# A change to a kernel

A Trainium2 kernel in raw Bass. Each change is traced through the code before it is run; then its result is given, and at the end why.

## The inputs

From the reference program:

~~~python
D_MODEL = 1024
BATCH = 1
SEQ = 512
DEPTH = 2
GRID_W = 64
CTX_LEN = 256
HEAD_DIM = 64
D_MIX = D_MODEL
A_HEADS = D_MIX // (2 * HEAD_DIM)
A_DIM = A_HEADS * HEAD_DIM
B_Q_HEADS = D_MIX // (2 * HEAD_DIM)
B_KV_HEADS = max(1, B_Q_HEADS // 4)
B_Q_DIM = B_Q_HEADS * HEAD_DIM
B_KV_DIM = B_KV_HEADS * HEAD_DIM
C_HEADS = D_MIX // HEAD_DIM
C_DIM = C_HEADS * HEAD_DIM
EVEN_SPLITS = (3 * A_DIM, A_DIM, A_HEADS, A_HEADS, A_HEADS, A_HEADS, B_Q_DIM, B_KV_DIM, B_KV_DIM)
IN_EVEN = sum(EVEN_SPLITS)
IN_ODD = 3 * C_DIM
SHORT_CONV = 3
DELTA_CHUNK = 64
Q_BLOCK = 128
NA_ROWS_MAX = 8
NA_COLS = 16
ROPE_THETA = 10000.0
N_EXPERTS = 16
EXPERT_FF = D_MODEL
EC_CAPACITY = 2
N_EVEN = (DEPTH + 1) // 2
N_ODD = DEPTH // 2
EPS = 1e-6
F32 = jnp.float32
kernel_name = 'hybrid_deltanet_gqa_natten_ecmoe_dit'
~~~

The reference program's inputs, by name, type and shape:

~~~text
x: float32 [1, 512, 1024]
c: float32 [1, 1024]
ctx: float32 [1, 256, 1024]
c_ctx: float32 [1024]
ada_w: float32 [2, 1024, 6144]
ada_b: float32 [2, 6144]
ln1_g: float32 [2, 1024]
ln2_g: float32 [2, 1024]
even_w_in: float32 [1, 1024, 2848]
even_conv_w: float32 [1, 3, 1536]
even_a_log: float32 [1, 2, 8]
even_dt_bias: float32 [1, 2, 8]
even_out_norm_g: float32 [1, 64]
even_q_norm_g: float32 [1, 64]
even_k_norm_g: float32 [1, 64]
even_w_out: float32 [1, 1024, 1024]
odd_w_in: float32 [1, 1024, 3072]
odd_rpb: float32 [1, 16, 15, 31]
odd_w_out: float32 [1, 1024, 1024]
router_w: float32 [2, 1024, 16]
expert_w_gate: float32 [2, 16, 1024, 1024]
expert_w_up: float32 [2, 16, 1024, 1024]
expert_w_down: float32 [2, 16, 1024, 1024]
final_norm_g: float32 [1024]
~~~

## The kernel

This version passes the check below. Parts that the changes do not touch are left out, as marked.

~~~python
from contextlib import ExitStack
import numpy as np
import concourse.bass as bass
from concourse import mybir
from concourse.alu_op_type import AluOpType as ALU
ACT = mybir.ActivationFunctionType
AX = mybir.AxisListType.X
F32 = mybir.dt.float32
P = 128
D = 1024
KT = D // P
CTX, LAT = 256, 512
# ... lines 13 to 18 left out
NE = 16
# ... lines 20 to 99 left out
        self.eng, self.sem, self.count = eng, sem, 0
# ... lines 101 to 110 left out
def bc(ap, shape):
    return ap.broadcast_to(shape)
def build(nc, t, out):
    ctx = ExitStack()
    with ctx:
        def sb(name, words):
            return ctx.enter_context(nc.sbuf_tensor(name + "_sb", [P, words], F32))
        def sem(name):
            return ctx.enter_context(nc.semaphore(name))
        ps = ctx.enter_context(nc.psum_tensor("ps", [P, 8, 512], F32))
        hs = sb("h", NT * D)
        H = hs[:, :].rearrange("p (t d) -> p t d", t=NT)
# ... lines 123 to 130 left out
        sT_t = sb("sT", KT * 32)
        sT = sT_t[:, :].rearrange("p (k m) -> p k m", k=KT)
# ... lines 133 to 138 left out
        EPSC, ONE = eps_t[:, 0:1], eps_t[:, 1:2]
        WORK = 53028 - NT * D - RING * D - 321 - 4 * D - 192 - 256 - 32 - 64 - 32 - 2 - 1536
        rows_sb = sb("modrows", 3 * 512)
        work = sb("work", WORK)
        def region(first, words, pattern=None, **kw):
            assert first + words <= WORK, (first, words, WORK)
            ap = work[:, first:first + words]
            return ap.rearrange(pattern, **kw) if pattern else ap
        gb_rows = nc.dram_tensor("gb_rows", [32, TOK], F32, kind="Internal").ap()
        xm_rows = nc.dram_tensor("xm_rows", [TOK, D], F32, kind="Internal").ap()
        hl_rows = nc.dram_tensor("hl_rows", [LAT, D], F32, kind="Internal").ap()
        hc_rows = nc.dram_tensor("hc_rows", [CTX, D], F32, kind="Internal").ap()
        attn_rows = nc.dram_tensor("attn_rows", [2 * NT, P, AH * P], F32, kind="Internal").ap()
        mask_rows = nc.dram_tensor("mask_rows", [2 * NT, P, AH * P], F32, kind="Internal").ap()
        beta_rows = nc.dram_tensor("beta_rows", [2 * NT, P, AH * P], F32, kind="Internal").ap()
        w_land = [sem(f"w_land{s}") for s in range(RING)]
        w_free = sem("w_free")
        stream = []
        def add(kind, *args):
            stream.append((kind, args))
            return len(stream) - 1
        def landed(pe, u):
            pe.wait_ge(w_land[u % RING], 16 * (u // RING + 1 + (3 * NPAIR if u >= U_MOE[0] else 0)))
            return ring[:, u % RING, :]
        small_in = sem("small_in")
# ... lines 164 to 170 stand in the diff
        modT_mm = sem("modT_mm")
        modT_ok = sem("modT_ok")
        gate_mm = sem("gate_mm")
        gate_ok = sem("gate_ok")
        dve_step = sem("dve_step")
        rows_t = rows_sb
        ROWS = rows_t[:, :].rearrange("p (r n) -> p r n", r=3)
        SEL = region(31100, 8 * P, "p (s m) -> p s m", s=8)
        GROW = region(28360, 512)
        cT = region(24000, 2 * KT)
        cT_e = region(24020, 2 * KT)
        def LB(l):
            return l
        def ada_unit(l, n):
            r, k = n // 16, n % 16 // 2
            i = MODROWS[r][n % 2]
            return t["ada_w"][l, k * P:(k + 1) * P, i * D:(i + 1) * D], r, k, i
        def ada_at(l, n):
            return U_GATE0 + n - 16 if l == 0 and n >= 16 else U_ADA[l] + n
        def ada_matmuls(pe, l, n, bank):
            _, r, k, i = ada_unit(l, n)
            w = landed(pe, ada_at(l, n))
            for a in range(2):
                q = 2 * (n % 2) + a
# ... lines 195 to 237 left out
        def ada_finish_dve(dve, l, rows):
            done = 2 * l + rows[0]
            dve.wait_ge(modT_mm, done + 1)
# ... lines 241 to 246 left out
                        last = nc.vector.tensor_copy(dst, src)
            last.then_inc(modT_ok, 1)
            dve.wait_ge(modT_ok, 2 * done + 1)
            dve.wait_ge(small_in, 16 * SMALL_IN)
            for w in rows:
                for v in range(2):
                    last = nc.vector.scalar_tensor_tensor(SCALE[:, l, w, v, :], MOD[:, l, v, 1 + 3 * w, :], 1.0,
                                                          lnT[:, 2 * l + w, :], ALU.add, ALU.mult)
            last.then_inc(modT_ok, 1)
        NORMS = ["n1_0", "n1_1"]
        MODULATED = {"n1_0": 2, "n2_0": 4, "n1_1": 6, "n2_1": 6}
        sq_ok = sem("sq_ok")
        rt_ok = sem("rt_ok")
        rc_ok = sem("rc_ok")
        xn_ok = sem("xn_ok")
        tr_ok = sem("tr_ok")
        am_ok = sem("am_ok")
        ac_ok = sem("ac_ok")
        def before(n):
            done = NORMS.index(n)
            return done, 2 * NT * done, KT * done
        def roots_before(n):
            return (NT + 1) * NORMS.index(n)
        def tiles_before(l):
            return NT + 2 * NT * l
# ... lines 272 to 278 stand in the diff
            lo = min(tiles)
            root_table(act)
            for i, tt in enumerate(tiles):
                ready(act, i)
                if i >= 2:
                    act.wait_ge(sq_ok, tiles0 + i - 1)
                nc.scalar.activation(junk[:, i % 2, :], H[:, tt, :], ACT.Square, accum_out=stat_t[:, tt:tt + 1]) \
                    .then_inc(sq_ok, 1)
                if by_tile:
                    act.wait_ge(sq_ok, tiles0 + i + 1)
                    nc.scalar.activation(stat_t[:, 8 + tt:9 + tt], stat_t[:, tt:tt + 1], ACT.Sqrt, bias=EPSC, scale=1.0 / D) \
# ... lines 290 to 296 stand in the diff
                return
            act.wait_ge(modT_ok, MODULATED[n])
            for k in range(KT):
                act.wait_ge(tr_ok, KT * runs + k + 1)
                nc.scalar.activation(A[:, k, 0:CTX], ps[:, 2 * (k % 2) + 1, 0:CTX], ACT.Identity,
                                     scale=SCALE[:, int(n[-1]), w, 1, k:k + 1], bias=MOD[:, int(n[-1]), 1, 3 * w, k:k + 1]) \
                    .then_inc(ac_ok, 1)
        def norm_rows_dve(dve, n, tiles, xn):
            dve.wait_ge(rt_ok, roots_before(n) + 1)
            nc.vector.reciprocal(stat_t[:, 16 + tiles[0]:16 + NT], stat_t[:, 8 + tiles[0]:8 + NT]).then_inc(rc_ok, 1)
            dve.wait_ge(rc_ok, roots_before(n) + 1)
            for tt in tiles:
                nc.vector.tensor_scalar(xn[:, tt, :], H[:, tt, :], stat_t[:, 16 + tt:17 + tt], None, ALU.mult) \
                    .then_inc(xn_ok, 1)
        def norm_row_dve(dve, n, i, tt, xn):
            dve.wait_ge(rt_ok, roots_before(n) + i + 1)
            nc.vector.reciprocal(stat_t[:, 16 + tt:17 + tt], stat_t[:, 8 + tt:9 + tt]).then_inc(rc_ok, 1)
            dve.wait_ge(rc_ok, roots_before(n) + i + 1)
            nc.vector.tensor_scalar(xn[:, tt, :], H[:, tt, :], stat_t[:, 16 + tt:17 + tt], None, ALU.mult).then_inc(xn_ok, 1)
        def norm_dve(dve, n, w, A, by_column=False):
            runs, tiles0, ctx0 = before(n)
            dve.wait_ge(modT_ok, MODULATED[n])
            for k in range(KT):
                dve.wait_ge(tr_ok, KT * runs + k + 1)
                dst, src = A[:, k, LO:LO + LAT], ps[:, 2 * (k % 2), :]
                if by_column:
                    dst = dst.rearrange("p (c r) -> p r c", r=8)
                    src = src.rearrange("p (r c) -> p r c", r=8)
                nc.vector.tensor_scalar(dst, src, SCALE[:, int(n[-1]), w, 0, k:k + 1], MOD[:, int(n[-1]), 0, 3 * w, k:k + 1],
                                        ALU.mult, ALU.add).then_inc(am_ok, 1)
        def norm_pe(pe, n, tiles, xn, ctx_too):
            runs, tiles0, ctx0 = before(n)
            pe.wait_ge(xn_ok, tiles0 + len(tiles))
            for k in range(KT):
                if k >= 2:
                    pe.wait_ge(am_ok, KT * runs + k - 1)
                    if ctx_too:
                        pe.wait_ge(ac_ok, ctx0 + k - 1)
                for tt in tiles:
# ... lines 336 to 342 stand in the diff
        JUNK = region(13312, 2 * D, "p (b d) -> p b d", b=2)
        QKB = region(7168, NT * 640, "p (t n) -> p t n", t=NT)
        VB = region(11008, NT * P, "p (t n) -> p t n", t=NT)
        ZS = region(11776, NT * 512, "p (t n) -> p t n", t=NT)
        AB = region(14848, NT * 32, "p (t d w h) -> p t d w h", t=NT, d=2, w=2)
        GB = region(15040, NT * 32, "p (t d w h) -> p t d w h", t=NT, d=2, w=2)
        def small(n, words=96):
            return region(15232 + 96 * n, words)
        LA, TMPG, TMPE = small(0), small(1), small(2)
        EG, EK, EGL, GLAST = small(3), small(4), small(5), small(6)
        SS, RS = small(7, 192), region(16096, 104)
        RSUM = RS[:, 0:48]
        NEGM = RS[:, 48:52]
        RINV = RS[:, 56:104]
        QT = region(16200, 4 * TOK, "p (c t) -> p c t", c=4)
        PB = region(19272, 4 * TOK, "p (b e n) -> p b e n", b=2, e=2)
        KTB = region(22344, TOK)
        PT = region(23112, 4 * TOK, "p (b e n) -> p b e n", b=2, e=2)
        RBG = region(26440, 2 * 512, "p (b n) -> p b n", b=2)
        ROPE = region(26184, 256, "p (t w c) -> p t w c", t=LT, w=2)
        RTMP = region(26440, 4 * 320, "p (w n) -> p w n", w=4)
        GAIN = region(27720, 640)
        SQJ = region(28360, 1280, "p (b n) -> p b n", b=2)
        ROWT = region(29640, TOK)
        DTB, ALOG = region(30408, 16), region(30424, 16)
# ... lines 368 to 457 left out
        def gates_logs_dve(dve, step):
            dve.wait_ge(tp_dve, NT)
            dve.wait_ge(qtp_load, 16 * 7)
            nc.vector.tensor_tensor(v4(LA), AB[:, :, :, 0, :],
                                    bc(DTB.rearrange("p (d h) -> p d h", d=2).unsqueeze(1), [P, NT, 2, 8]),
# ... lines 463 to 465 left out
            nc.vector.scalar_tensor_tensor(LA.rearrange("p (t m) -> p t m", t=NT),
                                           LA.rearrange("p (t m) -> p t m", t=NT), -1.0,
                                           bc(ALOG.unsqueeze(1), [P, NT, 16]), ALU.mult, ALU.mult).then_inc(ab_la, 1)
            step(nc.vector.tensor_scalar(v4(TMPG), GB[:, :, :, 1, :], 1.0, None, ALU.add))
            nc.vector.reciprocal(GB[:, :, :, 1, :], v4(TMPG)).then_inc(ab_beta, 1)
        def gates_sums_dve(dve, step):
            dve.wait_ge(g_mm, 1)
            step(nc.vector.tensor_copy(GB[:, :, :, 0, :], v4(ps[:, 7, 0:96])))
            nc.vector.tensor_tensor(v4(GLAST), v4(ps[:, 7, 96:192]), GB[:, :, :, 0, :], ALU.subtract).then_inc(g_diff, 1)
# ... lines 475 to 478 left out
        def gates_logs_act(act):
# ... lines 480 to 487 left out
            nc.scalar.activation(TMPE, TMPE, ACT.Ln, bias=ONE).then_inc(ab_e, 1)
# ... lines 489 to 512 left out
        def bnorm_dve(dve, step):
# ... lines 514 to 521 left out
            for tt in range(NT):
# ... lines 523 to 525 left out
                step(nc.vector.tensor_tensor(x, x, bc(SS[:, 128 + tt * 10:138 + tt * 10].unsqueeze(2), [P, 10, HD]),
# ... lines 527 to 532 left out
                cos, sin = (bc(ROPE[:, tt - CT, w, :].unsqueeze(1), [P, 10, 32]) for w in range(2))
# ... lines 534 to 538 left out
                nc.vector.tensor_tensor(x1, T[0], T[1], ALU.subtract)
# ... lines 540 to 570 left out
        done = 0
        for count in (1, 2, 1, 2, 2, 1, 2, 1, 2, 2, 1, 1, 2, 1, 2, 1):
            MODULATION.append([(1, m) for m in range(done, done + count)])
            done += count
        ROWS_AT = (4, 8, 13, 18)
        SCORES = ps[:, 0:3, :].rearrange("p b n -> p (b n)")
        def gqa_pe(pe):
# ... lines 578 to 629 left out
            def spread(tt):
                pe.wait_ge(gq_rinv, tt + 1)
                pe.wait_ge(gq_ptd, 4 * tt + 4)
                for c in range(4):
                    for e in range(2):
                        i = 8 * tt + 2 * c + e
                        mm = pe.matmul(ps[half(e), 5, c * P:(c + 1) * P], bc(RINV[:, i:i + 1], [P, HD]), IDENT,
# ... lines 637 to 704 left out
        def gqa_act(act):
            def exponentials(n):
                if n >= 2:
                    act.wait_ge(gq_tr, exps(n - 1))
                i, at = 2 * (n % 2), 2 * n
                if short(n):
                    for e in range(2):
                        act.wait_ge(gq_max, at + e + 1)
                        nc.scalar.activation(PB[:, n % 2, e, 0:CTX], ps[:, 2 * e, 0:CTX], ACT.Exp, bias=NEGM[:, i + e:i + e + 1],
                                             accum_out=RSUM[:, at + e:at + e + 1]).then_inc(gq_exp, 1)
                    return
                act.wait_ge(gq_max, at + 1)
                nc.scalar.activation(PB[:, n % 2, 0, 0:512], ps[:, 0, :], ACT.Exp, bias=NEGM[:, i:i + 1],
                                     accum_out=RSUM[:, at:at + 1]).then_inc(gq_exp, 1)
                act.wait_ge(gq_max, at + 2)
                nc.scalar.activation(PB[:, n % 2, 1, :], SCORES[:, TOK:2 * TOK], ACT.Exp, bias=NEGM[:, i + 1:i + 2],
                                     accum_out=RSUM[:, at + 1:at + 2]).then_inc(gq_exp, 1)
                nc.scalar.activation(PB[:, n % 2, 0, 512:TOK], ps[:, 1, 0:256], ACT.Exp, bias=NEGM[:, i:i + 1],
                                     accum_out=RINV[:, at:at + 1]).then_inc(gq_exp, 1)
# ... lines 724 to 844 left out
                    nc.vector.scalar_tensor_tensor(y, x[:, 2:n + 2], CW[:, c, 2:3], y, ALU.mult, ALU.add).then_inc(cv_c, 1)
                if c >= 2:
                    m = c - 2
                    dve.wait_ge(cv_tr, m + 1)
                    nc.vector.tensor_copy(QKVT[:, CT:NT, m * P:(m + 1) * P],
                                          ps[:, 4 + 2 * (m % 2), :].rearrange("p (t n) -> p t n", n=P)).then_inc(cv_outd, 1)
                if c == CONV_TILES - 2:
                    dnorm_sums_dve(dve)
                elif c == CONV_TILES - 1:
                    dnorm_roots_dve(dve, step)
                    dnorm_scale_dve(dve, 0)
                elif c >= CONV_TILES:
                    dnorm_scale_dve(dve, c - CONV_TILES + 1)
        ORDER = [(0, 0), (1, 1), (1, 0), (0, 1), (2, 0), (5, 1), (3, 0), (4, 1), (4, 0), (3, 1), (5, 0), (2, 1)]
        RUNS = [(0, 4), (4, 6), (6, 12)]
        FIRST = 4
        def heads(first, n=P):
            return region(first, 8 * n, "p (h n) -> p h n", h=8)
        WX = ring_t[:, :].rearrange("p (s h n) -> p s h n", s=8, h=8)
        RMS = [region(0, 4096, "p (s h n) -> p s h n", s=4, h=8), WX[:, 4:8]]
        GTS = [H[:, 2:4, 0:512], H[:, 2:4, 0:512], region(19288, 1024, "p (t n) -> p t n", t=2)]
        EBS = [heads(4096), heads(5120), heads(6144), heads(19288)]
        VLO = region(7168, 1024, "p (m n) -> p m n", m=32)
        NB = region(8192, 1024, "p (c r) -> p c r", c=32)
        T64S = [H[:, first:first + 2, 0:512].rearrange("p t (h n) -> p t h n", h=8) for first in (0, 4)] + [
# ... lines 870 to 876 stand in the diff
        ATB = region(5120, 2048, "p (b h n) -> p b h n", b=2, h=8)
        RR, VN = heads(7168, HD), heads(7680, HD)
        KTL = region(10240, 1024, "p (b h n) -> p b h n", b=2, h=8)
        DSS = region(20312, 96 * 3, "p (w n) -> p w n", w=3)
        DSILU = region(20600, 1)
        def DJ(tt):
            return H[:, 2 + 2 * (tt % 2):4 + 2 * (tt % 2), 0:512]
        def RM(g):
            return RMS[g % 2]
        def EB(n):
            return EBS[n % 4]
        def attn(i, h):
            if i < FIRST:
                return H[:, 2 + 2 * (i % 2) + h // 4, h % 4 * P:(h % 4 + 1) * P]
            return ATB[:, i % 2, h, :]
        dn_qk, dn_zero = sem("dn_qk"), sem("dn_zero")
        row_land, tile_out = ([sem(f"{n}{b}") for b in range(4)] for n in ("row_land", "tile_out"))
        tile_in = [sem(f"tile_in{b}") for b in range(2)]
        (dn_e, dn_rb, dn_t, dn_kt, dn_qt, dn_rm, dn_eye, dn_v, dn_wd, dn_lp, dn_la, dn_ld, dn_cp, dn_cd, dn_ktl, dn_ok, dn_ra) = (
            sem("dn_" + n) for n in "e rb t kt qt rm eye v wd lp la ld cp cd ktl ok ra".split())
        GT_, V32_, G64_, VAB_ = range(4)
        def spilled(b, count):
            return 16 * (count + (2 * NT if b in (0, 3) else 0))
        def lp(stage, g, t_, d=1):
# ... lines 901 to 906 left out
        for lo, hi in RUNS:
            for i in range(lo, hi):
                done = [("rr", i)] if i == lo else []
                done += [("vn", i)] if ORDER[i][1] == 0 else []
                done += [("rr", i + 1)] if i + 1 < hi else []
                for key in done + [("s", i)]:
# ... lines 913 to 933 left out
        def g64(g, s):
            if g == 0 or s < 2:
                at = H[:, (2 if g < 2 else 3) + s, 0:512]
            else:
                at = region(4096 + 512 * (s - 2), 512)
            return at.rearrange("p (h n) -> p h n", h=8)
# ... lines 940 to 960 left out
        def dnorm_scale_dve(dve, g):
            dve.wait_ge(cv_outa, AK // P)
            for tt in GROUPS[g]:
                x = QKVT[:, tt, 0:AK].rearrange("p (h d) -> p h d", d=HD)
                nc.vector.tensor_tensor(x, x, bc(DSS[:, 2, tt * 16:tt * 16 + 16].unsqueeze(2), [P, 16, HD]),
# ... lines 966 to 1004 left out
        def levels_pe(pe, g, beside=None):
# ... lines 1006 to 1011 left out
            for t_ in range(2):
                for d in range(2):
                    s = 2 * t_ + d
                    for h in range(8):
                        for b in range(2):
                            a, c = slice(64 * b, 64 * b + 32), slice(64 * b + 32, 64 * b + 64)
                            o = d * 256 + h * 32
                            mm = pe.matmul(ps[c, LBANK[t_][b], o:o + 32], rm[a, s, h, c], VLO[a, 8 * s + h, :],
                                           start=True, stop=True)
                mm.then_inc(dn_lp, 1)
            for t_ in range(2):
                n = 2 * g + t_
                pe.wait_ge(dn_la, lv(GT_, g, t_))
                if g == 2:
                    pe.wait_ge(dn_ld, lv2(GT_, t_))
                for d in range(2):
                    s = 2 * t_ + d
                    for h in range(8):
                        o = d * 256 + h * 32
                        for b in range(2):
                            a, c = slice(64 * b, 64 * b + 32), slice(64 * b + 32, 64 * b + 64)
                            gt, v = GT[c, t_, o:o + 32], VUP[c, 8 * s + h, :]
                            if d == 0 or b == 1:
                                mm = pe.matmul(ps[a, LBANK[t_][b], o:o + 32], gt, v, start=True, stop=True)
                            if d == 1 or b == 0:
                                mm = pe.matmul(ps[c, LBANK[t_][b], o:o + 32], v, gt, start=True, stop=True)
                mm.then_inc(dn_lp, 1)
            for t_ in range(2):
                n = 2 * g + t_
# ... lines 1041 to 1047 stand in the diff
                    for h in range(8):
                        low = t64[0:64, t_, h, :] if d == 0 else WX[0:64, w_slots(g) + s, h, 0:64]
                        mm = pe.matmul(ps[64:128, LBANK[t_][d], h * 64:h * 64 + 64], rm[0:64, s, h, 64:128], low,
                                       start=True, stop=True)
                    mm.then_inc(dn_lp, 1)
            for t_ in range(2):
                n = 2 * g + t_
                for d in range(2):
                    s = 2 * t_ + d
                    if g == 2 and d == 1:
                        pe.wait_ge(dn_ld, lv2(G64_, t_))
                    else:
                        pe.wait_ge(dn_la, lv(G64_, g, t_))
                    for h in range(8):
                        gg = g64(g, s)[64:128, h, :]
                        if d == 0:
                            mm = pe.matmul(ps[0:64, LBANK[t_][d], h * 64:h * 64 + 64], gg,
                                           WX[64:128, w_slots(g) + s, h, 64:128], start=True, stop=True)
                        else:
                            mm = pe.matmul(ps[64:128, LBANK[t_][d], h * 64:h * 64 + 64], t64[64:128, t_, h, :], gg,
                                           start=True, stop=True)
                    mm.then_inc(dn_lp, 1)
            if beside:
                beside()
        def new_values_pe(pe, i):
# ... lines 1073 to 1156 left out
        def diag(v, s):
            return v.rearrange("p (t d h) n -> p d t h n", t=2, d=2)[:, s]
        def levels_act(act, g):
# ... lines 1160 to 1169 left out
            for b in range(2):
                r = slice(32 * b, 32 * b + 32)
                nc.scalar.copy(t64[r, :, :, 32 * b:32 * b + 32], diag(VLO, 0)[r])
                r = slice(64 + 32 * b, 96 + 32 * b)
                nc.scalar.copy(t64[r, :, :, 32 * b:32 * b + 32], diag(VUP, 1)[r])
# ... lines 1175 to 1234 left out
                gated_square(act, n)
            gated_roots(act, 0, 2)
            levels_act(act, 2)
            yt_act(act, 0)
            yt_act(act, 1)
            for i in range(*RUNS[2]):
                chunk_act(act, i)
                if i == 9:
                    gated_square(act, 2)
                elif i == 10:
                    gated_roots(act, 2, 3)
                    gated_square(act, 3)
        def prep_dve(dve, g, step):
            for t_ in range(2):
                dve.wait_ge(dn_t, 4 * g + t_ + 3)
                if t_ == 0:
                    dve.wait_ge(rm_in[g % 2], 64 * (g // 2 + 1) + (IN_B if g == 1 else 0))
                for s in (2 * t_, 2 * t_ + 1):
                    r = RM(g)[:, s].rearrange("p (b e) n -> p b e n", e=2)
                    nc.vector.tensor_tensor(r, gram_view(t_, 0), r, ALU.mult).then_inc(dn_rm, 1)
                for s in (2 * t_, 2 * t_ + 1):
                    n = 4 * g + s
                    dve.wait_ge(row_land[n % 4], 16 * (g + 1))
                    e = EB(n).rearrange("p (b e) n -> p b e n", e=2)
# ... lines 1259 to 1279 stand in the diff
            nc.vector.memset(T64S[g][0:32, :, :, 32:64], 0.0)
            nc.vector.memset(T64S[g][96:128, :, :, 0:32], 0.0).then_inc(dn_v, 1)
        def levels_dve(dve, stage):
            g, t64, GT = 2, T64S[2], GTS[2]
            if stage == GT_:
                dve.wait_ge(tile_out[3], spilled(3, 3))
            w = WX[:, w_slots(g):w_slots(g) + 4].rearrange("p (t d) h n -> p d t h n", d=2)
            if stage == V32_:
                dve.wait_ge(dn_zero, g // 2 + 1)
            for t_ in range(2):
                dve.wait_ge(dn_lp, lp(stage, g, t_))
                if stage == GT_:
                    nc.vector.tensor_scalar(GT[96:128, t_, :], ps[96:128, LBANK[t_][1], :], -1.0, None, ALU.mult) \
                        .then_inc(dn_ld, 1)
                elif stage == V32_:
                    nc.vector.tensor_copy(w[64:96, 0, t_, :, 96:128], pair_psum(slice(64, 96), LBANK[t_][1], 0))
                    nc.vector.tensor_copy(t64[64:96, t_, :, 32:64], pair_psum(slice(64, 96), LBANK[t_][1], 1))
                    nc.vector.tensor_copy(w[96:128, 1, t_, :, 64:96], pair_psum(slice(96, 128), LBANK[t_][1], 1)) \
                        .then_inc(dn_ld, 1)
                elif stage == G64_:
                    nc.vector.tensor_scalar(g64(g, 2 * t_ + 1)[64:128].rearrange("p h n -> p (h n)"),
                                            ps[64:128, LBANK[t_][1], :], -1.0, None, ALU.mult).then_inc(dn_ld, 1)
                else:
                    nc.vector.tensor_copy(w[64:128, 1, t_, :, 0:64],
                                          ps[64:128, LBANK[t_][1], :].rearrange("p (h n) -> p h n", h=8)).then_inc(dn_ld, 1)
        def col(v):
            return bc(v.unsqueeze(2), [P, 8, HD])
        def chunk_rest_dve(dve, i, step):
# ... lines 1308 to 1312 left out
            last = nc.vector.tensor_tensor(RR, v, RR, ALU.subtract)
# ... lines 1314 to 1341 left out
        def chunks_dve(dve, run, step, inverse, between, beside=None):
# ... lines 1343 to 1375 left out
                else:
                    gated_gain(dve, step, stage)
            def beside(i):
                if i < 8:
                    gated_gain(dve, step, i - 2)
                elif i == 9:
                    gated_sums(dve, 2)
                elif i == 10:
                    gated_inverse(dve, step, 2, 3)
                    gated_scale(dve, step, 2)
                    gated_sums(dve, 3)
            chunks_dve(dve, 2, step, inverse, 0, beside)
            gated_inverse(dve, step, 3, 4)
            gated_scale(dve, step, 3)
            gated_sums(dve, 4)
            gated_sums(dve, 5)
            for n in (4, 5):
                gated_inverse(dve, step, n, n + 1)
                gated_scale(dve, step, n)
        def eye_pool(pool, g):
            if g > 0:
                pool.wait_ge(dn_v, 3 * g - 1)
            nc.gpsimd.memset(WB.rearrange("p i c -> p (i c)"), 0.0).then_inc(dn_eye, 1)
            pool.wait_ge(dn_eye, 2 * g + 1)
# ... lines 1400 to 1405 stand in the diff
            if n >= 1:
                pool.wait_ge(tile_out[0], 16 * n)
            beta = GB[:, tt, d, 1, :].rearrange("p (t h) -> p t h", t=2)
            nc.gpsimd.tensor_tensor(BETA, DECAY(n), bc(beta.unsqueeze(3), [P, 2, 4, P]), ALU.mult).then_inc(dn_rb, 1)
            mask = AMASK[:, d, :].unsqueeze(1).unsqueeze(1)
            nc.gpsimd.tensor_tensor(DECAY(n), DECAY(n), bc(mask, [P, 2, 4, P]), ALU.mult).then_inc(dn_rb, 1)
        def levels_pool(pool, g):
            pool.wait_ge(dn_v, 3 * g + 2)
            pool.wait_ge(dn_zero, g // 2 + 1)
            pool.wait_ge(dn_eye, 2 * min(g + 2, 3))
            w = WX[:, w_slots(g):w_slots(g) + 4].rearrange("p (t d) h n -> p d t h n", d=2)
# ... lines 1417 to 1424 stand in the diff
                g = [lo for lo, _ in RUNS].index(i)
                pool.wait_ge(dn_la, lv(VAB_, g, 1))
                if g == 2:
                    pool.wait_ge(dn_ld, lv2(VAB_, 1))
            if i >= 2:
                pool.wait_ge(dn_cp, cp("sm", i - 2))
            k = QKVT[:, tt, 512:1024].rearrange("p (h n) -> p h n", h=8)
            nc.gpsimd.tensor_tensor(KTL[:, i % 2], k, col(v4(EK)[:, tt, d, :]), ALU.mult).then_inc(dn_ktl, 1)
        def zero_pool(first):
            nc.gpsimd.memset(ring_t[:, first * 1024:(first + 4) * 1024], 0.0).then_inc(dn_zero, 1)
        def dn_pool(pool):
            pool.wait_ge(masks_in, 32)
            for n in range(2 * NT):
                decay_pool(pool, n)
            pool.wait_ge(cv_c, CONV_TILES)
            nc.gpsimd.memset(S.rearrange("p d q n -> p (d q n)"), 0.0)
            pool.wait_ge(cv_tr, CONV_TILES)
# ... lines 1442 to 1453 stand in the diff
            zero_pool(4)
            levels_pool(pool, 2)
            for i in range(6, 12):
                keys_pool(pool, i)
        yb_in = sem("yb_in")
        def grouped_turned(sp):
            sp.wait_ge(dn_lp, lp(VAB_, 2, 1, 1))
            sp.wait_ge(gq_o, NT)
            for tt in range(NT - 1):
                sp.dma_start(YT[:, tt, 0:4, :].rearrange("p k n -> p (k n)"), YC[:, tt, 512:1024]).then_inc(yb_in, 16)
            sp.wait_ge(dn_cp, cp("x", 5))
            stream_units(sp, U_OUT0, U_OUT0 + 1)
            stream_units(sp, U_OUT0 + 3, U_OUT0 + 4)
        def decays_in(sp, b):
            for n in DECAYS[b]:
                tt, d = PREP[n]
                for half in range(2):
                    first = 16 * d + 4 * half
                    sp.dma_start(DECAY(n)[:, half], gb_rows[first:first + 4, tt * P:(tt + 1) * P].partition_broadcast(P)) \
                        .then_inc(decay_in[b % 2], 16)
        def decays_first(sp):
            sp.wait_ge(gq_pv, PAIRS)
            sp.wait_ge(gq_o, NT)
            sp.dma_start(AMASK, t["masks"].rearrange("p (d n) -> p d n", d=2)).then_inc(masks_in, 16)
# ... lines 1478 to 1566 left out
        def gated_gain(dve, step, n):
            zs = ZS[:, YORDER[n], :].rearrange("p (h d) -> p h d", d=HD)
            step(nc.vector.tensor_tensor(zs, zs, bc(GO.unsqueeze(1), [P, 8, HD]), ALU.mult))
        def gated_scale(dve, step, n):
            tt = YORDER[n]
            o = YC[:, tt, 0:512].rearrange("p (h d) -> p h d", d=HD)
            step(nc.vector.tensor_tensor(o, o, bc(OSS[:, 2, sums_of(n)].unsqueeze(2), [P, 8, HD]), ALU.mult))
# ... lines 1574 to 1595 left out
        def outproj0_pe(pe):
            def half_products(j, blocks):
                tt, half = YORDER[j // 2], j % 2
                for k in blocks:
# ... lines 1600 to 1606 left out
                if j < 2 * NT - 1 and blocks[-1] == KT - 1:
# ... lines 1608 to 1691 left out
        TURN_BANKS, LOGIT_BANK, BACK_BANK = ((1, 3), (0, 1)), (7, 2), (4, 3)
# ... lines 1693 to 1714 left out
        def route_spread_pe(pe, l):
            pe.wait_ge(rl_ok, logits_ok(l, 1))
            for v in range(2):
                mm = pe.matmul(ps[:, BACK_BANK[l], P + v * NE:P + (v + 1) * NE], bc(IDENT[0:2, v:v + 1], [2, P]), CROW,
# ... lines 1719 to 1779 left out
        def router_weights_dve(dve, l):
            dve.wait_ge(mo["wr"], 16 * (l + 1))
            nc.vector.memset(CVEC.rearrange("p v e -> p (v e)"), 0.0)
            for v in range(2):
                nc.vector.tensor_tensor(WRM[:, v], WR, bc(SCALE[:, l, 1, v, :].unsqueeze(2), [P, KT, NE]), ALU.mult)
# ... lines 1785 to 1810 left out
        def route_logits_dve(dve, l, n):
            tt = routed_tiles(l)[n]
            dve.wait_ge(rl_mm, logits_mm(l, 2 * n + 4))
            groups = ps[:, BACK_BANK[l], 0:P].rearrange("p (j e) -> p e j", j=4)[:, 0:NE, :]
            nc.vector.tensor_reduce(LG[:, tt, :], groups, AX, ALU.add).then_inc(lg_ok, 1)
# ... lines 1816 to 1897 left out
        def pick_dve(dve, l, step):
# ... lines 1899 to 1902 left out
            nc.vector.tensor_tensor(LG[:, t0:, :], lg, bc(MX[:, 0, t0:NT].unsqueeze(2), [P, n, NE]), ALU.subtract) \
# ... lines 1904 to 1907 left out
            if l == 0:
                nc.vector.tensor_tensor(AFFS[:, 1, :, 0:NE], LG[:, 0:CT, :], bc(MX[:, 2, 0:CT].unsqueeze(2), [P, CT, NE]), ALU.mult)
            nc.vector.tensor_tensor(AFFS[:, 0:3:2, :, 0:NE], LG[:, CT:, :].rearrange("p (h c) e -> p h c e", h=2),
                                    bc(MX[:, 2, CT:NT].rearrange("p (h c) -> p h c", h=2).unsqueeze(3), [P, 2, 2, NE]),
# ... lines 1912 to 1926 left out
            step(nc.vector.tensor_tensor(PICKF[0:NE, 0:CAP_L], picks, OTHER_ID, ALU.subtract))
            nc.vector.tensor_tensor(TOPS[0:NE, CAP_L:2 * CAP_L], tops, OTHER, ALU.max)
            step(nc.vector.tensor_tensor(LARGER, LARGER, PICKF[0:NE, 0:CAP_L], ALU.mult))
            nc.vector.scalar_tensor_tensor(PICKF[0:NE, :].rearrange("p (e s) -> p e s", e=2),
                                           bc(LARGER.unsqueeze(1), [NE, 2, CAP_L]), float(CTX),
                                           bc(OTHER_ID.unsqueeze(1), [NE, 2, CAP_L]), ALU.add, ALU.add).then_inc(mo["sid"], 1)
            if l == 0:
                more = TOPS[C0:C0 + NE, CAP_C:4 * CAP_C].rearrange("p (b s) -> p b s", b=3)
                nc.vector.tensor_copy(more, bc(TOPS[C0:C0 + NE, 0:CAP_C].unsqueeze(1), [NE, 3, CAP_C]))
                picks = PICKU[C0:C0 + NE, 0:CAP_C]
                nc.vector.tensor_copy(PICKF[C0:C0 + NE, 0:2 * CAP_C].rearrange("p (e s) -> p e s", e=2),
                                      bc(picks.unsqueeze(1), [NE, 2, CAP_C]))
# ... lines 1939 to 2018 left out
        def moe_pe(pe, l, u0):
# ... lines 2020 to 2074 left out
            def back_to_tokens(p, groups):
                for g in groups:
# ... lines 2077 to 2092 left out
            def pair(p):
                product(p, 0, XP, rows_c, 0, 4)
                if l == 1 and p == 0:
                    for e in range(NE):
                        mm = pe.matmul(ps[:, 6 + e // 8, e % 8 * CAP_L:(e % 8 + 1) * CAP_L], bc(IDENT[0:NE, e:e + 1], [NE, P]),
# ... lines 2098 to 2159 left out
        def moe_dve(dve, l, u0, step):
# ... lines 2161 to 2167 left out
            def added(p, groups):
                for g in groups:
# ... lines 2170 to 2237 left out
        def moe_pool(pool, l):
            def at(picks):
                return bass.IndirectOffsetOnAxis(ap=picks, axis=0)
            def gather(p):
                pool.indirect_dma_start(XG, None, xm_rows, at(TOKL[:, p:p + 1])).then_inc(mp["got"], 16)
                if l == 0:
                    if p == 0:
                        pool.wait_ge(mo["sg"], 2)
                    pool.indirect_dma_start(XGC[0:64], None, xm_rows, at(TOKC[0:64, p:p + 1])).then_inc(mp["gotc"], 16)
# ... lines 2247 to 2255 left out
            for p in range(NPAIR):
# ... lines 2257 to 2263 left out
                done = p
                for e in range(2):
                    r = slice(CAP_L * e, CAP_L * e + CAP_L)
                    pool.wait_ge(mp["yl"], done + 1) if e == 0 else pool.wait_ge(mp["addl"], 32 * done + 16)
                    pool.indirect_dma_start(hl_rows, at(TOKH[0:CAP_L, 2 * p + e:2 * p + e + 1]), YL[l][r], None, compute_op=ALU.add) \
# ... lines 2269 to 2271 left out
                    pool.indirect_dma_start(hc_rows.rearrange("t (n d) -> (t n) d", n=2),
                                            at(TOKX[0:2 * CAP_C, 2 * p + e:2 * p + e + 1]), YC0[r], None,
# ... lines 2274 to 2402 left out
        def oatt_pe(pe):
# ... lines 2404 to 2435 left out
            def spread(c, n):
                pe.wait_ge(gq_rinv, R0 + c + 1)
                pe.wait_ge(gq_pta, G1 + n)
                for j in range(LT):
                    for e in range(2):
                        i = 8 * c + 2 * j + e
                        mm = pe.matmul(ps[half(e), 5, j * P:(j + 1) * P], bc(OINV[:, i:i + 1], [P, HD]), IDENT,
# ... lines 2443 to 2638 left out
            pe.wait_ge(s_silu, 1)
            for n in range(0, 16, 2):
                landed(pe, ada_at(0, n))
                landed(pe, ada_at(0, n + 1))
                ada_matmuls(pe, 0, n, 4)
                ada_matmuls(pe, 0, n + 1, 4)
            pe.wait_ge(consts_in, 16)
            ada_finish_pe(pe, 0, (0,))
            norm_pe(pe, "n1_0", range(NT), XN, True)
            proj_pe(pe)
            btrans_pe(pe)
            gqa_pe(pe)
            pe.wait_ge(gq_exp, exps(PAIRS))
            pe.wait_ge(hd_rb, NT)
            ada_gates_pe(pe, 0)
            conv_pe(pe)
            dn_pe(pe)
            outproj0_pe(pe)
            pick_pe(pe, 0)
            moe_pe(pe, 0, U_MOE[0])
            odd_pe(pe)
            pick_pe(pe, 1)
            moe_pe(pe, 1, U_MOE[1])
        @block.vector
# ... lines 2663 to 2669 stand in the diff
                ada_rows_dve(dve, 0, 0, 4)
                ada_finish_dve(dve, 0, (0,))
            norm_rows_dve(dve, "n1_0", range(NT), XN)
            modulation(dve)
            norm_dve(dve, "n1_0", 0, A)
            proj_dve(dve)
            gates_logs_dve(dve, step)
            bnorm_dve(dve, step)
            btrans_dve(dve)
            gqa_dve(dve, step)
            conv_dve(dve, step)
            dn_dve(dve, step)
            outproj_dve(dve, 0, U_OUT0, op_mm, op_x, op_ok, PROD, EVEN_BANKS)
            pick_dve(dve, 0, step)
            moe_dve(dve, 0, U_MOE[0], step)
            odd_dve(dve, step)
            pick_dve(dve, 1, step)
            moe_dve(dve, 1, U_MOE[1], step)
            final_dve(dve)
# ... lines 2689 to 2695 stand in the diff
                    act.wait_ge(x_in, 32)
            norm_act(act, "n1_0", range(NT), JUNK, True, 0, A, ready)
            proj_act(act)
            btrans_act(act)
            gqa_act(act)
            ada_finish_act(act, 0)
            conv_act(act)
            dn_act(act)
            gated_act(act)
            route_act(act, 0)
            pick_act(act, 0)
            moe_act(act, 0, U_MOE[0])
            odd_act(act)
            route_act(act, 1)
            pick_act(act, 1)
            moe_act(act, 1, U_MOE[1])
# ... lines 2712 to 2718 stand in the diff
            pool.dma_start(rows_t[:, :], t["adab"][1]).then_inc(ada1_in, 16)
            pool.wait_ge(g_rowT, 1)
            pool.dma_start(gb_rows, ROWT[0:32, :]).then_inc(g_rows, 16)
            dn_pool(pool)
            pool.wait_ge(yt_tr, 2)
            pool.wait_ge(yb_in, 16 * NT)
            pool.dma_start(H[:, 0:CT, :], t["ctx"].rearrange("(t p) d -> p t d", p=P)).then_inc(h_back, 16)
            pool.wait_ge(dn_ok, len(ORDER))
            pool.dma_start(WR, t["router"][0].rearrange("p (k e) -> p k e", k=KT)).then_inc(mo["wr"], 16)
            pool.wait_ge(yt_tr, NT)
            pool.dma_start(H[:, CT:NT, :], t["x"].rearrange("(t p) d -> p t d", p=P)).then_inc(h_late, 16)
            pool.dma_start(SEL1, t["sel"].rearrange("p (s m) -> p s m", s=8)).then_inc(ada1_in, 16)
            moe_pool(pool, 0)
            odd_pool(pool)
            pool.wait_ge(op_mm, OP0)
            pool.dma_start(WR, t["router"][1].rearrange("p (k e) -> p k e", k=KT)).then_inc(mo["wr"], 16)
            pool.dma_start(FING, t["fin_g"].partition_broadcast(P)).then_inc(fin_in, 16)
            moe_pool(pool, 1)
def kernel(**inputs):
    import concourse.bacc as _bacc
    from concourse.bass_utils import run_bass_kernel_spmd as _run
    arrays = lay_out({name: np.asarray(value) for name, value in inputs.items()})
    nc = _bacc.Bacc("TRN2", target_bir_lowering=False, num_devices=1)
    t = {name: nc.dram_tensor(name, list(value.shape), F32, kind="ExternalInput").ap() for name, value in arrays.items()}
# ... lines 2743 to 2746 left out
~~~

## The check

Each version is built for the chip and then run in the instruction-level simulator with its race detector on. The run must end, and the outputs must be finite and agree with the reference within bounds. A version can fail by a data race, a semaphore race, a deadlock, NaN or inf, wrong values, a read of memory that it has not written, or a refusal by the build. The simulator fills memory that was never written with NaN and refuses most reads of bytes that still belong to an earlier tile. The race detector takes semaphore waits and drains, with what follows from them, as order. Queue order serves between TensorE's matmuls and transposes, except in the row-tile case below; on another engine it does not order a compute instruction's write after an earlier compute instruction's read, whatever the distance. It also counts as data races, when nothing orders them, two engines on one PSUM bank and 32-partition quadrant, reads included; two matmuls from different row tiles of one tiling mode into one bank and quadrant; and two Pool instructions in which different Q7 cores both read or both write the same 16 partitions, the cores being counted from each operand's start partition. A wait on an engine's compute instruction covers its earlier compute instructions. Most reads of SBUF or PSUM bytes last written under another tensor's name are refused, padding included.

## Change 1, to the kernel above

~~~diff
--- before.py
+++ after.py
@@ -164,7 +164,7 @@
         consts_in = sem("consts_in")
         x_in = sem("x_in")
         s_silu = sem("s_silu")
-        sT_zero = sem("sT_zero")
+        pool_step = sem("pool_step")
         rows_in = sem("rows_in")
         ada1_in = sem("ada1_in")
         rows_ok = sem("rows_ok")
@@ -272,7 +272,7 @@
         def tile_roots_before(l):
             return 1 + 2 * NT * l
         def root_table(act):
-            act.wait_ge(dve_eps, 1)
+            act.wait_ge(dve_first, 1)
             nc.scalar.activation(stat_t[:, 30:31], EPSC, ACT.Sqrt)
         def norm_act(act, n, tiles, junk, ctx_too, w, A, ready, by_tile=False):
             runs, tiles0, ctx0 = before(n)
@@ -290,7 +290,7 @@
                         .then_inc(rt_ok, 1)
             if not by_tile:
                 act.wait_ge(sq_ok, tiles0 + len(tiles))
-                act.wait_ge(dve_eps, 1)
+                act.wait_ge(dve_first, 1)
                 nc.scalar.activation(stat_t[:, 8 + lo:8 + NT], stat_t[:, lo:NT], ACT.Sqrt,
                                      bias=EPSC, scale=1.0 / D).then_inc(rt_ok, 1)
             if not ctx_too:
@@ -336,7 +336,7 @@
                     bank, col = (2 * (k % 2) + 1, tt * P) if tt < CT else (2 * (k % 2), (tt - CT) * P)
                     tr = pe.transpose(ps[:, bank, col:col + P], xn[:, tt, cols(k)], IDENT)
                 tr.then_inc(tr_ok, 1)
-        dve_eps = sem("dve_eps")
+        dve_first = sem("dve_first")
         SMALL_IN = 2
         A = region(0, KT * AW, "p (k t) -> p k t", k=KT)
         XN = region(7168, NT * D, "p (t d) -> p t d", t=NT)
@@ -870,7 +870,8 @@
             region(8192, 1024, "p (t h n) -> p t h n", t=2, h=8)]
         WB = region(9216, 1024, "p (i c) -> p i c", i=32)
         VUP = region(10240, 1024, "p (m n) -> p m n", m=32)
-        OUTER = region(11264, 256)
+        SPLIT = 8
+        OUTER, OUTER_P = region(11264, SPLIT * 31), region(11520, 256)
         KTR = region(16200, NT * 512, "p (t q n) -> p t q n", t=NT, q=4)
         S = region(30504, 1024, "p (d q n) -> p d q n", d=2, q=4)
         DO = heads(31528, HD)
@@ -1041,7 +1042,7 @@
                 pe.wait_ge(dn_la, lv(V32_, g, t_))
                 if g == 2:
                     pe.wait_ge(dn_ld, lv2(V32_, t_))
-                pe.wait_ge(dn_wd, g + 1)
+                pe.wait_ge(dn_wd, 8 * (g + 1))
                 pe.wait_ge(dn_v, 3 * g + 3)
                 for d in range(2):
                     s = 2 * t_ + d
@@ -1259,21 +1260,23 @@
                     nc.vector.tensor_tensor(e, gram_view(t_, 1), e, ALU.mult).then_inc(dn_rm, 1)
         class Inverse:
             def __init__(self, dve, g, step):
-                self.g, self.step, self.done = g, step, 0
+                self.dve, self.g, self.step, self.done = dve, g, step, 0
                 dve.wait_ge(dn_ra, g + 1)
                 dve.wait_ge(dn_eye, 2 * (g + 1))
                 blocks = H[:, 4:6, 0:512].rearrange("p t (m c) -> p c t m", c=32)
-                step(nc.vector.transpose(NB.rearrange("p c (t m) -> p c t m", t=2), blocks))
+                nc.vector.transpose(NB.rearrange("p c (t m) -> p c t m", t=2), blocks).then_inc(dve_first, 1)
+                dve.wait_ge(dve_first, g + 2)
             def steps(self, count):
                 for j in range(self.done, min(self.done + count, 31)):
-                    k = 31 - j
-                    o = OUTER[:, 0:k * (j + 1)].rearrange("p (i c) -> p i c", i=k)
-                    self.step(nc.vector.tensor_tensor(o, bc(NB[:, j + 1:32, j:j + 1], [P, k, j + 1]),
-                                                      bc(WB[:, j:j + 1, 0:j + 1], [P, k, j + 1]), ALU.mult))
-                    self.step(nc.vector.tensor_tensor(WB[:, j + 1:32, 0:j + 1], WB[:, j + 1:32, 0:j + 1], o, ALU.subtract))
+                    k, n = 31 - j, min(j + 1, SPLIT)
+                    o = OUTER[:, 0:k * n].rearrange("p (i c) -> p i c", i=k)
+                    self.step(nc.vector.tensor_tensor(o, bc(NB[:, j + 1:32, j:j + 1], [P, k, n]),
+                                                      bc(WB[:, j:j + 1, 0:n], [P, k, n]), ALU.mult))
+                    self.step(nc.vector.tensor_tensor(WB[:, j + 1:32, 0:n], WB[:, j + 1:32, 0:n], o, ALU.subtract))
                     self.done = j + 1
             def end(self):
                 self.steps(31)
+                self.dve.wait_ge(pool_step, pool_steps(self.g + 1))
                 nc.vector.transpose(VLO.rearrange("p m c -> p c m"), WB.rearrange("p i c -> p c i")).then_inc(dn_v, 1)
                 nc.vector.transpose(VUP.rearrange("p m i -> p i m"), WB).then_inc(dn_v, 1)
         def levels_zero_dve(dve, g):
@@ -1400,6 +1403,24 @@
             flat = WB.rearrange("p i c -> p (i c)")
             first = flat[:, 0:32]
             nc.gpsimd.memset(bass.AP(first.tensor, first.offset, [first.ap[0], [33, 32]]), 1.0).then_inc(dn_eye, 1)
+        def pool_steps(groups):
+            return 1 + 2 * (31 - SPLIT) * groups
+        def late_columns_pool(pool, g):
+            pool.wait_ge(dn_eye, 2 * (g + 1))
+            pool.wait_ge(dve_first, g + 2)
+            if g > 0:
+                pool.wait_ge(dn_wd, 8 * g)
+            at = pool_steps(g)
+            for j in range(SPLIT, 31):
+                k, n = 31 - j, j + 1 - SPLIT
+                o = OUTER_P[:, 0:k * n].rearrange("p (i c) -> p i c", i=k)
+                nc.gpsimd.tensor_tensor(o, bc(NB[:, j + 1:32, j:j + 1], [P, k, n]),
+                                        bc(WB[:, j:j + 1, SPLIT:j + 1], [P, k, n]), ALU.mult).then_inc(pool_step, 1)
+                pool.wait_ge(pool_step, at + 1)
+                w = WB[:, j + 1:32, SPLIT:j + 1]
+                nc.gpsimd.tensor_tensor(w, w, o, ALU.subtract).then_inc(pool_step, 1)
+                pool.wait_ge(pool_step, at + 2)
+                at += 2
         def decay_pool(pool, n):
             tt, d = PREP[n]
             pool.wait_ge(dn_e, decays_to(n) + n + 1)
@@ -1417,8 +1438,7 @@
             for b in range(4):
                 r = slice(32 * b, 32 * b + 32)
                 for d in range(2):
-                    last = nc.gpsimd.tensor_copy(w[r, d, :, :, 32 * b:32 * b + 32], diag((VUP, VLO)[d], d)[r])
-            last.then_inc(dn_wd, 1)
+                    nc.gpsimd.tensor_copy(w[r, d, :, :, 32 * b:32 * b + 32], diag((VUP, VLO)[d], d)[r]).then_inc(dn_wd, 1)
         def keys_pool(pool, i):
             tt, d = ORDER[i]
             if first_of(i):
@@ -1442,12 +1462,15 @@
             pool.wait_ge(tile_out[3], 16 * 2 * NT)
             eye_pool(pool, 0)
             zero_pool(0)
+            late_columns_pool(pool, 0)
             eye_pool(pool, 1)
             levels_pool(pool, 0)
+            late_columns_pool(pool, 1)
             for i in range(4):
                 keys_pool(pool, i)
             eye_pool(pool, 2)
             levels_pool(pool, 1)
+            late_columns_pool(pool, 2)
             keys_pool(pool, 4)
             keys_pool(pool, 5)
             pool.wait_ge(dn_lp, lp(G64_, 1, 1, 1))
@@ -2663,7 +2686,7 @@
         def _(dve):
             step = Chain(dve, dve_step)
             nc.vector.memset(EPSC, EPS)
-            nc.vector.memset(ONE, 1.0).then_inc(dve_eps, 1)
+            nc.vector.memset(ONE, 1.0).then_inc(dve_first, 1)
             nc.vector.memset(A[:, :, CTX:LO], 0.0)
             nc.vector.memset(A[:, :, LO + LAT:AW], 0.0)
             def modulation(dve):
@@ -2689,7 +2712,7 @@
         @block.scalar
         def _(act):
             act.wait_ge(small_in, 32)
-            act.wait_ge(sT_zero, 1)
+            act.wait_ge(pool_step, 1)
             nc.scalar.activation(sT[:, :, 0:2], cT.rearrange("p (k v) -> p k v", v=2), ACT.Silu).then_inc(s_silu, 1)
             def ready(act, i):
                 if i == 0:
@@ -2712,7 +2735,7 @@
             final_act(act)
         @block.gpsimd
         def _(pool):
-            nc.gpsimd.memset(sT_t[:, :], 0.0).then_inc(sT_zero, 1)
+            nc.gpsimd.memset(sT_t[:, :], 0.0).then_inc(pool_step, 1)
             pool.wait_ge(am_ok, KT)
             pool.wait_ge(rows_ok, 2)
             pool.wait_ge(modT_mm, 2)
~~~

### Trace

1. The diff, in order.
- `sT_zero` becomes `pool_step`, and `dve_eps` becomes `dve_first` at its declaration, two act waits and the DVE memset.
- `OUTER` becomes 248 words at 11264; a new `OUTER_P` takes 256 words at 11520; `SPLIT = 8`.
- PE waits `dn_wd` at 8*(g+1).
- `Inverse` keeps `dve`, counts its first transpose on `dve_first`, limits its columns to the first 8, and waits on `pool_step` in `end`.
- New `pool_steps` and `late_columns_pool` handle columns 8 and up on Pool.
- `levels_pool` increments `dn_wd` once per copy, so 8 per group.
- `dn_pool` gains three `late_columns_pool` calls.
- The sT memset counts on `pool_step`, and act waits for 1.

2. Arithmetic split. Originally, step j subtracted NB[i,j]*WB[j,c] for c in 0..j. Now DVE does c in 0..min(j,7).
- j=0: k=31, n=1. j=7: k=24, n=8. j=30: k=1, n=8.
- Pool starts at j=8: k=22, n=1, `WB[:, 8:9, 8:9]`. Mid, j=19: k=12, n=12. Last, j=30: k=1, n=23, columns 8..30.

The two column ranges join without gap or overlap. A column's update reads only its own column of row j and NB, so neither engine needs the other's partial results. For j below 8, columns from 8 up need no work because WB starts as the identity. The values are preserved.

3. Scratch sizes. `OUTER` needs k*n at most 24*8=192 words, within 248. `OUTER_P` has k+n=24, so at most 144, within 256. `OUTER` ends at 11512, `OUTER_P` at 11776, where `ZS` begins. No printed live region is crossed except `VB` (11008..11776), which the old `OUTER` also crossed.

4. Can Pool overwrite `VB` while the GQA matmuls still read it? `decays_first` waits `gq_pv, PAIRS` before loading the masks, and Pool waits `masks_in, 32` at the head of `dn_pool`. Only one of the `masks_in` increments is printed, but 32 includes the 16 that follows the `gq_pv` wait. Pool writes `OUTER_P` later, so the printed reader is finished. Some region definitions near `AMASK` and `GO` are left out, so another owner of 11520..11776 cannot be excluded from the printed lines; nothing printed names one. All regions belong to the one tensor `work`, so no foreign-name read arises.

5. `dve_first` values. The memset makes 1. Inverse 0, 1, 2 make 2, 3, 4, and the DVE waits are g+2 = 2, 3, 4. Pool waits the same numbers. Act waits 1, which the memset alone provides, and later counts only exceed it. All increments come from DVE, and DVE waits for each transpose count before going on, so no wait can be met by a different increment than intended. The NB transpose is therefore complete before either engine reads NB, and the removed `step` is replaced by an equivalent wait.

6. `pool_step` values. The sT memset makes 1. Group 0 starts at 1 and runs 23 trips of two to 47; group 1 goes 47 to 93, group 2 goes 93 to 139. The first trip waits 2 and 3; the last trip of group 0 waits 46 and 47. `end` waits `pool_steps(g+1)` = 47, 93, 139. Every Pool product is awaited before its subtract, and every subtract before the next product, so the RAW on `o`, the RAW on WB rows and the WAR on `o` are all ordered by semaphore rather than queue order. The Trainium skill's "GPSIMD Engine Reference" warns that consecutive Pool instructions are no barrier between cores; these waits answer it.

7. WB between DVE and Pool. Pool fills it in `eye_pool`; DVE waits `dn_eye, 2 * (g + 1)` and Pool waits the same. During the steps the byte ranges are disjoint: row words 0..7 for DVE, 8.. for Pool. At `end`, DVE's own writes are chained by `step` and Pool's are covered by the `pool_step` wait, so both transposes read finished data. `eye_pool(1)` rewrites WB only after `dn_v` 2, the second transpose of group 0; `eye_pool(2)` after 5. Ordered.

8. NB across groups. Inverse(g+1) rewrites NB, and `T64S[2]` occupies the same 8192 region. Could Pool still be reading NB? Inverse g ends with the `pool_step` wait, which covers Pool's last NB read; the later DVE writes follow it. Closed for the order in which one inverse ends before the next begins, which `dn_eye` enforces: Inverse 1 needs 4, made by `eye_pool(1)` after `dn_v` 2.

9. Pool cores. The copies in `levels_pool` start at partition 32*b, so for b=1 cores 0 and 1 serve partitions 32..63, while the new 128-partition instructions serve them with cores 2 and 3. Does anything order them?
- `late_columns_pool(1)` follows `levels_pool(0)` and waits `dn_wd, 8`; `late_columns_pool(2)` waits 16. Eight copies per group supply exactly these.
- In the other direction, `levels_pool(0)` waits `dn_eye` 4, and `levels_pool(1)` waits 6, both later than the preceding late columns and the eye memsets.
- `levels_pool(2)` waits `dn_zero` 2, covering the preceding zero memset and the keys before it.

The late-column instructions all span 128 partitions from partition 0, so cores agree among themselves.

10. `dn_wd` consumers. PE waits 8, 16, 24 against 8, 16, 24 after the groups; none can pass early, since all increments are Pool's.

11. Deadlock. `late_columns_pool(0)` needs `dve_first` 2, which needs `dn_eye` 2 from the preceding `eye_pool(0)` and `dn_ra` 1. DVE's `end` needs 47, which Pool reaches without DVE steps. `late_columns_pool(1)` now precedes `keys_pool(0)`: would DVE need those keys before starting Inverse(1)? `chunks_dve` takes `inverse` and `between`, so an inverse is meant to be under way during a run's chunks. The construction sites and the producer of `dn_ra` are left out. `eye_pool(1)` already stands before keys 0..3, consistent with Inverse(1) starting first; the same holds for `eye_pool(2)` and keys 4, 5. Nothing printed closes a cycle, but this is the least certain place.

12. Legality. Pool operands are all in `work`, that is SBUF, fp32, full partitions with free-dimension broadcasts, like the broadcast products in `decay_pool`; no PSUM operand appears. `pool_steps` and `SPLIT` resolve by closure before the vector block runs. DVE operands start at partition 0, so the quadrant warning does not apply.

13. Weighing. No fault is established. The riskiest new access is Pool's concurrent writing of WB columns 8 and up beside DVE; it is closed by the disjoint column slices and by `self.dve.wait_ge(pool_step, pool_steps(self.g + 1))`. Residual risk lies in the unseen placement of Inverse(1) and Inverse(2) and in unseen owners of `OUTER_P`'s words. The forecast is a pass.

Verdict before the run: it passes the check (chance of passing: 81 in 100).

### Result

The version passed the check. It also gave the right result on a Trainium2 chip.

## Why change 1 passed

A near version failed with a data race:

~~~text
RaceCondition: Serialization hazard (Pool instruction with Q7 core 0 reading SBUF partitions 32-47 then Pool instruction with Q7 core 2 reading SBUF partitions 32-47): the earlier instruction is Pool instruction #88 and engine Pool is only synchronized with Pool instructions through #84 when the current instruction issues; two Q7 cores both reading, or both writing, the same 16 SBUF partitions at the same time can corrupt data and hang the Pool engine (seen on trn2 hardware). Make the Pool engine wait for the earlier instruction's completion before it issues the current one.
Earlier instruction:
[cut]
~~~

From that version to this one:

~~~diff
--- before.py
+++ after.py
@@ -1043,5 +1043,5 @@
                 if g == 2:
                     pe.wait_ge(dn_ld, lv2(V32_, t_))
-                pe.wait_ge(dn_wd, g + 1)
+                pe.wait_ge(dn_wd, 8 * (g + 1))
                 pe.wait_ge(dn_v, 3 * g + 3)
                 for d in range(2):
@@ -1409,4 +1409,6 @@
             pool.wait_ge(dn_eye, 2 * (g + 1))
             pool.wait_ge(dve_first, g + 2)
+            if g > 0:
+                pool.wait_ge(dn_wd, 8 * g)
             at = pool_steps(g)
             for j in range(SPLIT, 31):
@@ -1437,6 +1439,5 @@
                 r = slice(32 * b, 32 * b + 32)
                 for d in range(2):
-                    last = nc.gpsimd.tensor_copy(w[r, d, :, :, 32 * b:32 * b + 32], diag((VUP, VLO)[d], d)[r])
-            last.then_inc(dn_wd, 1)
+                    nc.gpsimd.tensor_copy(w[r, d, :, :, 32 * b:32 * b + 32], diag((VUP, VLO)[d], d)[r]).then_inc(dn_wd, 1)
         def keys_pool(pool, i):
             tt, d = ORDER[i]
~~~

The easiest place to break is the handover on Pool from `levels_pool` to `late_columns_pool`. The copies act on `r = slice(32 * b, 32 * b + 32)`, so at b=1 core 0 serves partitions 32-47. The new products span 128 partitions, and there core 2 serves 32-47. Both read, and Pool issue order does not separate the cores.

The added `pool.wait_ge(dn_wd, 8 * g)` orders them. `levels_pool(0)` gives 8 increments and `late_columns_pool(1)` waits 8; `levels_pool(1)` brings 16 and `late_columns_pool(2)` waits 16.

The near version lacked that wait. Its `dn_eye` and `dve_first` waits cover nothing after the eye memsets that the copies follow. Its message names core 0 reading 32-47 in #88, likely a b=1 copy, then core 2 reading 32-47, likely a late-column product, with Pool synchronized only through #84. The rule comes from the message.

In the kernel before the change, `keys_pool` at a run's first chunk came next. It waits for `dn_la` at `VAB_`, downstream of PE's `dn_wd` wait. Counting every copy made PE's wait become `8 * (g + 1)`. Whether one increment on the last copy, with a wait of g, would have served was not run.

The trace in hindsight. Step 9 decided it: it set cores 0 and 1 against cores 2 and 3 on partitions 32..63 and closed the pair with the waits of 8 and 16. Steps 5, 6 and 10 recount correctly: `dve_first` 2, 3, 4; `pool_step` 47, 93, 139; `dn_wd` 8, 16, 24.

Step 2 is false in "j=8: k=22, n=1": k = 31 - 8 = 23. Step 3's k+n=24 and maximum of 144 remain right.

Step 11 rested on left-out lines for where Inverse(1) and Inverse(2) start and what produces `dn_ra`; steps 3 and 4 left other owners of the `OUTER_P` words open. The pass settles that the run does not deadlock and that the checker finds no conflict in those words. The chip run gave the right result.

To carry over. When full-partition Pool work is moved directly behind Pool instructions that start at partition 32, 64 or 96, map each operand's partitions to cores from its own start, and find a Pool wait covering the earlier instructions. Recount every consumer when the increments per group change.
